# A change to a kernel

A Trainium2 kernel in raw Bass. Each change is traced through the code before it is run; then its result is given, and at the end why.

## The inputs

From the reference program:

~~~python
D_MODEL = 1024
BATCH = 1
SEQ = 256
DEPTH = 2
GRID_W = 64
CTX_LEN = 256
NORM_EPS = 1e-6
N_MOD = 6
MLA_HEADS = 8
MLA_NOPE = 64
MLA_ROPE = 32
MLA_V = 64
MLA_Q_LORA = 384
MLA_KV_LORA = 256
ROPE_THETA = 10000.0
Q_BLOCK = 128
ML_HEADS = 4
ML_QK = 32
ML_V = 64
ML_CHUNK = 64
RW_HEADS = 4
RW_N = 64
RW_W_LORA = 64
RW_A_LORA = 64
RW_G_LORA = 128
RW_LN_EPS = 64e-5
N_EXPERTS = 64
TOP_K = 8
N_GROUPS = 8
TOPK_GROUPS = 4
D_EXPERT = 256
D_SHARED = 256
ROUTED_SCALE = 2.5
MOE_BLOCK = 128
MLA_WIDTH = MLA_HEADS * MLA_V
ML_WIDTH = ML_HEADS * ML_V
RW_WIDTH = RW_HEADS * RW_N
N_BRANCHES = 3
MLA_IN = MLA_Q_LORA + MLA_KV_LORA + MLA_ROPE
ML_IN = 2 * ML_HEADS * ML_QK + 2 * ML_WIDTH + 4 * ML_HEADS
RW_IN = 3 * RW_WIDTH + 2 * RW_W_LORA + 2 * RW_A_LORA + RW_G_LORA
GATE_IN = N_BRANCHES * D_MODEL
D_IN = MLA_IN + ML_IN + RW_IN + GATE_IN
IN_SPLIT_IDX = (MLA_IN, MLA_IN + ML_IN, MLA_IN + ML_IN + RW_IN)
MLA_SPLIT_IDX = (MLA_Q_LORA, MLA_Q_LORA + MLA_KV_LORA)
~~~

The reference program's inputs, by name, type and shape:

~~~text
x: float32 [1, 256, 1024]
c: float32 [1, 1024]
ctx: float32 [1, 256, 1024]
c_ctx: float32 [1024]
w_mod: float32 [2, 1024, 6144]
b_mod: float32 [2, 6144]
g_mix: float32 [2, 1024]
g_ffn: float32 [2, 1024]
w_in: float32 [2, 1024, 5680]
g_cq: float32 [2, 384]
w_uq: float32 [2, 384, 768]
g_ckv: float32 [2, 256]
w_uk: float32 [2, 256, 512]
w_uv: float32 [2, 256, 512]
ml_b_i: float32 [2, 2, 4]
ml_b_f: float32 [2, 2, 4]
ml_g_norm: float32 [2, 256]
rw_mu: float32 [2, 1152]
rw_w0: float32 [2, 2, 256]
rw_w2: float32 [2, 2, 64, 256]
rw_a0: float32 [2, 2, 256]
rw_a2: float32 [2, 2, 64, 256]
rw_g2: float32 [2, 128, 256]
rw_k_k: float32 [2, 256]
rw_k_a: float32 [2, 256]
rw_r_k: float32 [2, 4, 64]
rw_lnx_w: float32 [2, 256]
rw_lnx_b: float32 [2, 256]
w_br_mla: float32 [2, 512, 1024]
w_br_ml: float32 [2, 256, 1024]
w_br_rw: float32 [2, 256, 1024]
w_out: float32 [2, 1024, 1024]
w_router: float32 [2, 1024, 64]
router_bias: float32 [2, 64]
w_e_gate: float32 [2, 64, 1024, 256]
w_e_up: float32 [2, 64, 1024, 256]
w_e_down: float32 [2, 64, 256, 1024]
w_s_gate: float32 [2, 1024, 256]
w_s_up: float32 [2, 1024, 256]
w_s_down: float32 [2, 256, 1024]
g_final: float32 [1024]
~~~

## The kernel

This version passes the check below. Parts that the changes do not touch are left out, as marked.

~~~python
from contextlib import ExitStack
import numpy as np
import concourse.bass as bass
from concourse import mybir
ALU = mybir.AluOpType
ACT = mybir.ActivationFunctionType
F32 = mybir.dt.float32
I32 = mybir.dt.int32
AX_X = mybir.AxisListType.X
P = 128
L = 2
D = 1024
KD = D // P
TC = 256
TX = 256
T = TC + TX
TT = T // P
EPS = 1e-6
HEADS, NOPE, ROPE, DV = 8, 64, 32, 64
QL, KVL = 384, 256
ATT_SCALE = float(NOPE + ROPE) ** -0.5
# ... lines 22 to 26 left out
E, TOPK, NG, TOPG = 64, 8, 8, 4
# ... lines 28 to 70 left out
CH_MLA, CH_UQ, CH_ML, CH_RW, CH_MERGE, CH_OUT = 12, 14, 15, 17, 20, 28
# ... lines 72 to 91 left out
for _name, _n in (("g_cq", 3), ("g_ckv", 2), ("ml_b", 1), ("ml_g", 2),
# ... lines 93 to 99 left out
for _name, _n in (("ident", 128), ("ones", 128), ("bd", 128), ("mlmask", 256), ("rwmask", 256), ("lev", 384),
                  ("reset", 512), ("cs", 512), ("sel", 1024), ("dup", 64), ("eye", 64), ("tri", 64), ("eps", 2), ("cond", 16),
# ... lines 102 to 109 left out
    def add(self, ins):
        self.n += 1
        ins.then_inc(self.sem, 1)
    def settle(self):
        self.eng.wait_ge(self.sem, self.n)
    def link(self, ins):
        self.add(ins)
        self.settle()
# ... lines 118 to 122 left out
def build(nc, xin, consts, smalls, wsm, wst, wexp, out):
    es = ExitStack()
    with es:
# ... lines 126 to 129 left out
        def signals(stage, **per_layer):
            return {n: sem(f"{stage}_{n}") for n in per_layer}, per_layer
        R = sb("resid", [P, KD, T])
        H = sb("normed", [P, KD, T])
# ... lines 134 to 138 left out
        MOD = sb("modv", [P, 48, 2])
# ... lines 140 to 142 left out
        A = sb("arena", [P, ARENA])
        ps = [es.enter_context(nc.psum_tensor(f"bank{i}", [P, 512], F32)) for i in range(8)]
        hx = [nc.dram_tensor(f"hidden_rows{l}", (TOKENS[l], D), F32, kind="Internal").ap() for l in range(L)]
        yrows = [nc.dram_tensor(f"expert_rows{l}", (TOKENS[l] * TOPK, D), F32, kind="Internal").ap() for l in range(L)]
        WK = sb("choice_weights", [P, TT, TOPK])
# ... lines 148 to 152 left out
        def cn(name, n, o=0):
            return CT[:, CN[name] + o:CN[name] + o + n]
        def sm(name, j=0, n=1):
            return S_[:, SM[name] + j:SM[name] + j + n]
        ident, ones, bd = cn("ident", P), cn("ones", P), cn("bd", P)
        def arena(at, *shape):
            n = int(np.prod(shape))
            v = A[:, at:at + n]
            if len(shape) == 2:
                v = v.rearrange("p (a b) -> p a b", b=shape[1])
            if len(shape) == 3:
                v = v.rearrange("p (a b c) -> p a b c", b=shape[1], c=shape[2])
            return v
        def in_slot(s):
            return W[:, s * CHUNK:(s + 1) * CHUNK]
        def chunk(j):
            return in_slot(j % RING)
# ... lines 170 to 175 left out
        NORM = dict(sq=KD, mm=1, rs=1, n=KD, h=2 * KD)
# ... lines 177 to 183 left out
        def norm_act_square(act, l, w, c0):
            for k in range(KD):
                nc.scalar.activation(SQ[:, k, c0:], R[:, k, c0:], ACT.Square).then_inc(norm["sq"], 1)
        def norm_pe(pe, l, w, c0):
            for k in range(KD):
                pe.wait_ge(norm["sq"], nth(w, l) * NORM["sq"] + k + 1)
                last = nc.tensor.matmul(ps[7][:, c0:], ones, SQ[:, k, c0:], start=(k == 0), stop=(k == KD - 1))
            last.then_inc(norm["mm"], 1)
        def norm_act_rs(act, ch, l, w, c0):
            act.wait_ge(norm["mm"], nth(w, l) * NORM["mm"] + 1)
            ch.link(nc.scalar.activation(RS[:, c0:], ps[7][:, c0:], ACT.Ln, scale=1.0 / D, bias=cn("eps", 1)))
            nc.scalar.activation(RS[:, c0:], RS[:, c0:], ACT.Exp, scale=-0.5).then_inc(norm["rs"], 1)
        def norm_dve(dve, l, w, c0):
            dve.wait_ge(norm["rs"], nth(w, l) * NORM["rs"] + 1)
            for k in range(KD):
                nc.vector.tensor_tensor(H[:, k, c0:], R[:, k, c0:], RS[:, c0:], ALU.mult).then_inc(norm["n"], 1)
        def norm_act_modulate(act, l, w, c0):
            v, shift = (0, 0) if w == "mix" else (1, 24)
            for k in range(KD):
                act.wait_ge(norm["n"], nth(w, l) * NORM["n"] + k + 1)
                for half in range(2):
                    if half * TC < c0:
                        continue
                    part = H[:, k, half * TC:(half + 1) * TC]
                    nc.scalar.activation(part, part, ACT.Identity, scale=AMX[:, v, k, half:half + 1],
                                                          bias=MOD[:, shift + k, half:half + 1]).then_inc(norm["h"], 1)
        def project(pe, bank, weights, j0, n):
            for k in range(KD):
                last = nc.tensor.matmul(bank, weights[:, k, j0:j0 + n], H[:, k, :], start=(k == 0), stop=(k == KD - 1))
            return last
        def cols(n, k):
            return chunk(n)[:, 0:CH_COLS[n]].rearrange("p (k m) -> p k m", k=k)
# ... lines 216 to 224 left out
        def mod_copy(act, l, j, row, bank):
            act.wait_ge(mod_mm, MOD_CHUNKS.index((l, j)) + 1)
            nc.scalar.activation(row[0:98, :], ps[bank][0:98, :], ACT.Copy).then_inc(mod_row, 1)
        def mod_turn(pe, l, j, i, row, bank):
            pe.wait_ge(mod_row, MOD_CHUNKS.index((l, j)) + 1)
            for m in range(4):
                at = (4 * i + m) * 2
                last = nc.tensor.matmul(ps[bank][:, at:at + 2], row[0:98, m * P:(m + 1) * P], cn("dup", 2)[0:98, :], start=True, stop=True)
            last.then_inc(mod_turned, 1)
        def mod_dve(dve, ch, chunks, bank):
            dve.wait_ge(mod_turned, MOD_CHUNKS.index(chunks[-1]) + 1)
            for i, (l, j) in enumerate(chunks):
                ch.add(nc.vector.tensor_tensor(MOD[:, 4 * j:4 * j + 4, :], ps[bank][:, 8 * i:8 * i + 8].rearrange("p (m c) -> p m c", c=2),
                                               bcast(cn("b_mod", 4, 48 * l + 4 * j), 2, 2), ALU.add))
            ch.settle()
            for l, j in chunks:
                for v, scale in ((0, 8), (1, 32)):
                    if j == scale // 4 + 1:
                        ch.link(nc.vector.scalar_tensor_tensor(AMX[:, v, :, :], MOD[:, scale:scale + KD, :], 1.0,
                                                               bcast(cn("g_norm", KD, 16 * l + 8 * v), 2, 2), ALU.add, ALU.mult))
        Z, ZSQ = arena(0, 5, T), arena(2560, 5, T)
# ... lines 246 to 315 stand in the diff
                pe.wait_ge(mla["pte"], l * MLA["pte"] + u + 1)
                if h % 2 == 0 and h >= 4 and q == units[0][1]:
                    pe.wait_ge(mla["oe"], l * MLA["oe"] + h // 2 - 1)
                for k in range(nk):
                    last = nc.tensor.matmul(ps[h // 2 % 2][64 * (h % 2):64 * (h % 2) + 64, q * P:(q + 1) * P],
# ... lines 321 to 351 stand in the diff
                nk = units[u][2]
# ... lines 353 to 388 stand in the diff
                nc.vector.tensor_copy(BR[:, j, c0:], ps[j % 2][:, c0:]).then_inc(mla["oe"], 1)
# ... lines 390 to 400 stand in the diff
        zq = [arena(at, T) for at in (0, 1024, 1536, 16448)]
        gI, gF, g1, g2_, gB, gA, gM = (arena(3072 + 512 * i, T) for i in range(7))
        gOne = arena(6656, T)
        RT = arena(7168, 3, T)
        VA = arena(8960, TT, MLH, P)
        cols_of = arena(11008, 2, TT, 64)
        Db = arena(11520, 3, T)
        dtmp = arena(13056, 2, TT, P)
        hd = [arena(14336 + 1024 * d, TT, MLH * ML_V) for d in range(2)]
        MbS = arena(17408, 2, T)
        Sb = arena(3072, 2, 1280)
        squares = arena(5632, TT, MLH * ML_V)
        dns, h_ms, h_rs = arena(16384, 2, TT), arena(16400, TT, MLH), arena(16416, TT, MLH)
        ml, ML = signals("ml", z=7, zm=1, zev=5, oev=2, vev=2, ab=1, ln=1, mb_in=1, e=2, ra=3, mb=8, mbs=8, dg=8,
                                                    qk=36, d=36, s=36, pv=8, h=8, hs=2, sq=2, rd=2, so=2, rs=1, hn=2, ht=2, out=2)
        QK_BANK, PV_BANK, MB_BANK = (2, 3, 4), (5, 6), (0, 1)
        V_W = ML_V + 1
        def pieces_ml(l):
            c0 = 0 if l == 0 else TC
            out_ = []
            for u in range(2 * MLH):
                if u < MLH:
                    per = [(s, s * P, T, s * P) for s in range(TT)]
                else:
                    per = [(1, 0, T, 128), (0, 0, 128, 0), (0, 256, 512, None), (3, 256, 512, 384), (2, 256, 384, 256)]
                at = 0
                for s, j0, j1, dg in per:
                    j0 = max(j0, c0)
                    dg = None if dg is not None and dg < c0 else dg
                    if j0 < j1:
                        out_.append((u, s, j0, j1, dg, at))
                        at += j1 - j0
            return out_
        def of_unit(l, u):
            return [(p, x) for p, x in enumerate(pieces_ml(l)) if x[0] == u]
        def ml_pe(pe, l):
            t0 = 0 if l == 0 else TC // P
# ... lines 438 to 442 left out
            pe.wait_ge(mla["oe"], l * MLA["oe"] + 4)
            for j in range(2):
                project(pe, ps[j][:, :], front, j * P, P).then_inc(ml["z"], 1)
            for t in range(TT):
                for k in range(KD):
                    last = nc.tensor.matmul(ps[2 + t // 2][:, (t % 2) * 256:(t % 2 + 1) * 256], H[:, k, t * P:(t + 1) * P], front[:, k, 256:512],
# ... lines 449 to 454 left out
            for i, row in enumerate((0, 2)):
                for t in range(TT):
                    last = nc.tensor.transpose(ps[7][:, (i * TT + t) * 64:(i * TT + t + 1) * 64], RT[0:64, row, t * P:(t + 1) * P], ident[0:64, 0:64])
            last.then_inc(ml["ra"], 1)
            project(pe, ps[5][:, :], tail, P, P).then_inc(ml["z"], 1)
            pe.wait_ge(ml["zev"], l * ML["zev"] + 5)
            def stabiliser(u):
                if u >= 2:
                    pe.wait_ge(ml["mbs"], l * ML["mbs"] + u - 1)
                nc.tensor.matmul(ps[MB_BANK[u % 2]][:, :], cn("sel", P, u * P), RT[:, 1, :], start=True, stop=True).then_inc(ml["mb"], 1)
            def qk(p, piece):
                u, s, j0, j1, dg, at = piece
# ... lines 467 to 469 left out
                elif p < 2:
# ... lines 471 to 473 left out
                nc.tensor.matmul(ps[QK_BANK[p % 3]][:, j0:j1], zk[:, s * P:(s + 1) * P], zq[h][:, j0:j1],
                                 start=True, stop=True).then_inc(ml["qk"], 1)
            def pv(u, t):
# ... lines 477 to 484 left out
                for n, (_, s, j0, j1, dg, at) in enumerate(seen):
                    c = at + t * P - j0
# ... lines 487 to 491 left out
            for u in range(2 * MLH):
                todo = list(range(t0, TT)) if u else []
                for n, (p, piece) in enumerate(of_unit(l, u)):
# ... lines 495 to 503 left out
        def ml_turn_back(pe, l):
            t0 = 0 if l == 0 else TC // P
            pe.wait_ge(ml["hn"], l * ML["hn"] + 2)
            for i in range(2):
                for t in range(t0, TT):
                    last = nc.tensor.transpose(ps[4 + i][:, t * P:(t + 1) * P], hd[0][:, t, i * P:(i + 1) * P], ident)
                last.then_inc(ml["ht"], 1)
        def ml_act(act, ch, l):
            act.wait_ge(ml["ab"], l * ML["ab"] + 1)
            ch.link(nc.scalar.activation(g1[0:64, :], gF[0:64, :], ACT.Abs))
            ch.link(nc.scalar.activation(g1[0:64, :], g1[0:64, :], ACT.Exp, scale=-1.0))
            nc.scalar.activation(g1[0:64, :], g1[0:64, :], ACT.Ln, bias=1.0).then_inc(ml["ln"], 1)
            act.wait_ge(ml["z"], l * ML["z"] + 2)
            act.wait_ge(ml["zm"], l * ML["zm"] + 1)
            for h in range(MLH):
                q = slice(32 * h, 32 * h + 32)
                nc.scalar.activation(zq[h][q, :], ps[0][q, :], ACT.Copy, scale=float(MLQK) ** -0.5).then_inc(ml["zev"], 1)
            act.wait_ge(ml["z"], l * ML["z"] + 3)
            nc.scalar.activation(zk, ps[1][:, :], ACT.Copy).then_inc(ml["zev"], 1)
            act.wait_ge(ml["mb_in"], l * ML["mb_in"] + 1)
            nc.scalar.activation(RT[0:32, 2, :], g2_[0:32, :], ACT.Exp, scale=-1.0).then_inc(ml["e"], 1)
            nc.scalar.activation(seg(RT[32:64, 2, :]), rev(g2_[32:64, :]), ACT.Exp, scale=-1.0).then_inc(ml["e"], 1)
            act.wait_ge(ml["z"], l * ML["z"] + 6)
            nc.scalar.activation(so[:, 0, :], ps[4][:, :], ACT.Copy).then_inc(ml["oev"], 1)
            act.wait_ge(ml["ra"], l * ML["ra"] + 2)
            nc.scalar.activation(cols_of[:, :, :, :], ps[7][:, :].rearrange("p (i t r) -> p i t r", i=2, t=TT), ACT.Copy).then_inc(ml["ra"], 1)
            act.wait_ge(ml["z"], l * ML["z"] + 7)
            nc.scalar.activation(so[:, 1, :], ps[5][:, :], ACT.Copy).then_inc(ml["oev"], 1)
            def stabiliser(u):
# ... lines 533 to 536 left out
                nc.scalar.activation(MbS[:, u % 2, :], ps[MB_BANK[u % 2]][:, :], ACT.Copy).then_inc(ml["mbs"], 1)
            stabiliser(0)
            act.wait_ge(ml["ra"], l * ML["ra"] + 3)
            for u in range(2 * MLH):
                d, h = divmod(u, MLH)
                for n, (p, (_, s, j0, j1, dg, at)) in enumerate(of_unit(l, u)):
# ... lines 543 to 547 left out
                    todo = [(Db[:, p % 3, x0:x1], MbS[:, u % 2, x0:x1], -1.0)
                            for x0, x1 in ([(j0, j1)] if dg is None else [(j0, dg), (dg + P, j1)]) if x0 < x1]
# ... lines 550 to 552 left out
                    for dst, src, scale in todo:
                        last = nc.scalar.activation(dst, src, ACT.Exp, scale=scale, bias=a)
# ... lines 555 to 560 left out
            for i, ts in enumerate(halves(l)):
                act.wait_ge(ml["hs"], l * ML["hs"] + i + 1)
                nc.scalar.activation(squares[:, ts, :], hd[0][:, ts, :], ACT.Square).then_inc(ml["sq"], 1)
            act.wait_ge(ml["rd"], l * ML["rd"] + 2)
            t0 = 0 if l == 0 else TC // P
            ch.link(nc.scalar.activation(h_rs[:, t0:, :], h_ms[:, t0:, :], ACT.Ln, scale=1.0 / ML_V, bias=cn("eps", 1)))
            nc.scalar.activation(h_rs[:, t0:, :], h_rs[:, t0:, :], ACT.Exp, scale=-0.5).then_inc(ml["rs"], 1)
# ... lines 568 to 574 left out
        def ml_dve(dve, ch, l):
# ... lines 576 to 608 left out
            def diagonals(u):
# ... lines 610 to 612 left out
                nc.vector.scalar_tensor_tensor(dtmp[:, u % 2, t0:, :], MbS[:, u % 2, c0:].rearrange("p (t m) -> p t m", m=P), -1.0,
                                               bcast(cn("mlmask", P, P * (u // MLH)), 1, nt), ALU.mult, ALU.add).then_inc(ml["dg"], 1)
# ... lines 615 to 628 left out
            for u in range(2 * MLH):
                for n, (p, (_, s, j0, j1, dg, at)) in enumerate(of_unit(l, u)):
# ... lines 631 to 634 left out
                    nc.vector.tensor_tensor(Sb[:, u % 2, at:at + j1 - j0], ps[QK_BANK[p % 3]][:, j0:j1], Db[:, p % 3, j0:j1], ALU.mult).then_inc(ml["s"], 1)
# ... lines 636 to 643 left out
            for i, ts in enumerate(halves(l)):
                dve.wait_ge(ml["sq"], l * ML["sq"] + i + 1)
                nc.vector.tensor_reduce(h_ms[:, ts, :], squares[:, ts, :].rearrange("p t (h v) -> p t h v", h=MLH), AX_X, ALU.add).then_inc(ml["rd"], 1)
            dve.wait_ge(ml["rs"], l * ML["rs"] + 1)
# ... lines 648 to 651 left out
            for i in range(2):
                dve.wait_ge(ml["so"], l * ML["so"] + i + 1)
                dve.wait_ge(ml["ht"], l * ML["ht"] + i + 1)
                nc.vector.scalar_tensor_tensor(BR[:, 4 + i, c0:], ps[4 + i][:, c0:], sm("ml_g", i), so[:, i, c0:], ALU.mult, ALU.mult).then_inc(ml["out"], 1)
# ... lines 656 to 662 left out
        NL, ZT, XT, X = ((arena(9224 + 512 * i, T), ring(512 * i, T)) for i in range(4))
# ... lines 664 to 699 left out
        def rw_pe(pe, l):
            for j in range(9):
# ... lines 702 to 704 left out
                if j >= 4:
                    pe.wait_ge(rw["zev"], l * RW["zev"] + j - 3)
# ... lines 707 to 834 left out
        def rw_act(act, ch, l):
            for j in range(9):
# ... lines 837 to 842 left out
                nc.scalar.activation(dst, ps[j % 4][:, :].rearrange("p (s t) -> p s t", s=2), ACT.Copy).then_inc(rw["zev"], 1)
# ... lines 844 to 847 left out
            nc.scalar.activation(YA[:, :, :], KK[:, :, :], ACT.Square).then_inc(rw["kc"], 1)
            act.wait_ge(rw["kc"], l * RW["kc"] + 4)
            ch.link(nc.scalar.activation(KDS[:, :, :], KDS[:, :, :], ACT.Ln))
            nc.scalar.activation(KDS[:, :, :], KDS[:, :, :], ACT.Exp, scale=-0.5).then_inc(rw["kc"], 1)
            for d in range(2):
                mods = late_mod(l, d)
                for pr in PAIRS:
                    act.wait_ge(rw["lr"], l * RW["lr"] + 4 * d + 2 * pr + 1)
                    nc.scalar.activation(sgm[pr], ps[2 * pr][:, :], ACT.Sigmoid, bias=sm("w0", 2 * d + pr)).then_inc(rw["sg"], 1)
                    act.wait_ge(rw["lr"], l * RW["lr"] + 4 * d + 2 * pr + 2)
                    nc.scalar.activation(aa[pr], ps[2 * pr + 1][:, :], ACT.Sigmoid, bias=sm("a0", 2 * d + pr)).then_inc(rw["sg"], 1)
                if d == 0:
                    for pr in PAIRS:
                        act.wait_ge(rw["tok"], l * RW["tok"] + pr + 1)
                        nc.scalar.activation(VT[pr][:, :, :], ps[4 + pr][:, :].rearrange("p (c f) -> p c f", c=NC), ACT.Copy).then_inc(rw["tokc"], 1)
                for pr in PAIRS:
                    act.wait_ge(rw["gc"], l * RW["gc"] + 2 * d + pr + 1)
                    nc.scalar.activation(ex1[pr], Gp[pr], ACT.Exp, scale=-DEC).then_inc(rw["ex"], 1)
                    nc.scalar.activation(ex2[pr], Gc[pr], ACT.Exp, scale=DEC).then_inc(rw["ex"], 1)
                    nc.scalar.activation(ex3[pr], Gc[pr], ACT.Exp, scale=-DEC).then_inc(rw["ex"], 1)
                mod_copy(act, *mods[0], LROW[0], ROWS_BANK)
                for pr in PAIRS:
                    act.wait_ge(rw["tok"], l * RW["tok"] + 2 * d + pr + 3)
                    for b, dst in enumerate((BT[pr], KT[pr])):
                        nc.scalar.activation(dst[:, :, :], ps[TOK_BANK[pr][b]][:, :].rearrange("p (c f) -> p c f", c=NC), ACT.Copy).then_inc(rw["tokc"], 1)
                for v in range(1, 6):
                    for pr in PAIRS:
                        act.wait_ge(rw["zt"], l * RW["zt"] + 12 * d + 2 * v + pr + 1)
                        nc.scalar.activation(ZT[pr], ps[4 + pr][:, :], ACT.Copy).then_inc(rw["ztc"], 1)
                    if v < len(mods):
                        mod_copy(act, *mods[v], LROW[v % 2], ROWS_BANK)
                for i, c in enumerate(ORDER[d]):
                    act.wait_ge(rw["step"], of_step(l, d, i, "rh", 0))
                    nc.scalar.activation(RH[0][:, i % 2, :], ps[RH_BANK[0]][:, 0:64], ACT.Copy, scale=-1.0).then_inc(rw["step0"], 1)
                    act.wait_ge(rw["step"], of_step(l, d, i, "uu", 0))
                    nc.scalar.activation(UU[0][:, i % 2, :], ps[UU_BANK[0]][:, 0:64], ACT.Copy).then_inc(rw["step0"], 1)
                    if i < NC - 1:
                        act.wait_ge(rw["step"], of_step(l, d, i, "sn", 0))
                        pl = c * C + (C - 1 if d == 0 else 0)
                        nc.scalar.activation(ST[0][:, (i + 1) % 2, :], ps[SN_BANK[0]][:, 0:64], ACT.Copy, scale=ex3[0][:, pl:pl + 1]).then_inc(rw["step0"], 1)
            for pr in range(2):
                act.wait_ge(rw["yd"], l * RW["yd"] + pr + 1)
                nc.scalar.activation(sq_[pr], YA[:, pr, :], ACT.Square).then_inc(rw["yq"], 1)
            for pr in range(2):
                act.wait_ge(rw["ys"], l * RW["ys"] + pr + 1)
                ch.link(nc.scalar.activation(sq_[pr], ps[4 + pr][:, :], ACT.Ln, scale=1.0 / RN, bias=cn("eps", 1, 1)))
                nc.scalar.activation(sq_[pr], sq_[pr], ACT.Exp, scale=-0.5).then_inc(rw["yr"], 1)
        def rw_dve(dve, ch, l):
# ... lines 896 to 899 left out
            for j in range(9):
                z = ZP[:, j % 2, :].rearrange("p (s t) -> p s t", s=2)
                dve.wait_ge(rw["zev"], l * RW["zev"] + j + 1)
# ... lines 903 to 923 left out
            for d in range(2):
# ... lines 925 to 930 left out
                for pr in PAIRS:
# ... lines 932 to 941 left out
                    dve.wait_ge(rw["ex"], l * RW["ex"] + 6 * d + 3 * pr + 3)
# ... lines 943 to 947 left out
                def blocks(v, pr):
                    nc.vector.tensor_tensor(by_chunk(NL[pr]), MB[pr][:, :, 0:64], bcast(cn("lev", 64, 64 * v), 1, NC), ALU.mult).then_inc(rw["nl"], 1)
# ... lines 950 to 958 left out
                for pr in PAIRS:
                    dve.wait_ge(rw["nl"], l * RW["nl"] + 12 * d + pr + 1)
                    nc.vector.tensor_tensor(by_chunk(X[pr]), bcast(cn("eye", 64), 1, NC), by_chunk(NL[pr]), ALU.subtract).then_inc(rw["xd"], 1)
                for pr in PAIRS:
                    dve.wait_ge(rw["zt"], l * RW["zt"] + 12 * d + pr + 1)
                    dve.wait_ge(rw["xd"], x_is(l, d, 0, pr))
                    nc.vector.tensor_tensor(by_chunk(XT[pr]), bcast(cn("eye", 64), 1, NC), by_chunk(ps[4 + pr][:, :]), ALU.subtract).then_inc(rw["xd"], 1)
# ... lines 966 to 1107 left out
        def ro_pe(pe, l):
# ... lines 1109 to 1126 left out
                    nc.tensor.matmul(ps[2][:, t * E:(t + 1) * E], cn("before", P) if u == t else ones, r_sel[:, u, :],
                                     start=(u == t0), stop=(u == t))
# ... lines 1129 to 1134 left out
            nc.tensor.matmul(ps[1][:, E:2 * E], ones[0:E, :], r_beats[0:E, :], start=True, stop=True).then_inc(ro["ranked"], 1)
# ... lines 1136 to 1145 left out
            nc.tensor.matmul(ps[3][:, 7 * E:8 * E], ones[0:E, :], r_cnt[0:E, :], start=True, stop=True).then_inc(ro["ranked"], 1)
            shared_gate_up(pe, l, 1)
        def ro_act(act, l):
# ... lines 1149 to 1153 left out
            for n, t in enumerate(range(t0, TT)):
                for half in range(2):
# ... lines 1156 to 1158 left out
                    nc.scalar.activation(HTB[:, n % 2, half * 512:(half + 1) * 512], ps[4 + 2 * (n % 2) + half][:, :],
                                         ACT.Copy).then_inc(ro["hc"], 1)
        def ro_dve(dve, ch, l):
# ... lines 1162 to 1204 left out
            col = slice(0, E)
# ... lines 1206 to 1210 left out
            ch.link(V.tensor_tensor(r_ties[col, :], r_ties[col, :], cn("before", E)[col, :], ALU.mult))
            V.tensor_tensor(r_beats[col, :], r_beats[col, :], r_ties[col, :], ALU.add).then_inc(ro["rk"], 1)
# ... lines 1213 to 1222 left out
            V.tensor_scalar(r_tab[col, 4, :], ident[col, 0:E], r_n[col, 0:1], None, ALU.mult).then_inc(ro["rk"], 1)
# ... lines 1224 to 1254 left out
            for i, (t, k) in enumerate(chosen):
                ch.add(V.scalar_tensor_tensor(r_junk[:, i % 2, :], r_cs[:, t, :], float(k + 1), r_at[:, t, :], ALU.is_equal, ALU.mult,
                                              accum_out=r_dk[:, t, k:k + 1]))
# ... lines 1258 to 1282 left out
            V.tensor_scalar(r_cnt[col, :], ident[col, 0:E], r_n[col, 1:2], None, ALU.mult).then_inc(ro["rk"], 1)
# ... lines 1284 to 1288 left out
        def choice_weights(ch, l, part):
# ... lines 1290 to 1298 left out
            else:
                chosen = [(t, k) for t in range(t0, TT) for k in range(TOPK)]
                for i, (t, k) in enumerate(chosen[(part - 1) * len(chosen) // 2:part * len(chosen) // 2]):
                    ch.link(V.scalar_tensor_tensor(r_junk[:, i % 2, :], r_cs[:, t, :], float(k + 1), r_wt[:, t, :], ALU.is_equal, ALU.mult,
                                                   accum_out=WK[:, t, k:k + 1]))
# ... lines 1304 to 1472 left out
        def px_pe(pe, l, before):
# ... lines 1474 to 1565 left out
            for n, t in enumerate(tiles):
                pe.wait_ge(cb["c"], l * CB["c"] + TOPK * (n + 1))
                for m in range(KD):
                    last = nc.tensor.matmul(ps[m][:, t * P:(t + 1) * P], ACC[:, t, m * P:(m + 1) * P], ident, start=False, stop=(n == len(tiles) - 1))
# ... lines 1570 to 1572 left out
        def px_act(act, l, before):
# ... lines 1574 to 1579 left out
            def copy_rows(s):
                return nc.scalar.activation(XT_[:, s, 0:4 * P], ps[0][:, :], ACT.Copy)
            def sigmoid(s):
                return nc.scalar.activation(SG[:, s, :], ps[2 + s][:, 0:2 * P], ACT.Sigmoid)
            def copy_hidden(s):
                return nc.scalar.activation(HDT[:, s, :], ps[4][:, 0:2 * P], ACT.Copy)
            def copy_out(s):
                return nc.scalar.activation(YB[s][:, 0:512], ps[5][:, :], ACT.Copy)
# ... lines 1588 to 1627 left out
        def px_dve(dve, ch, l, before):
# ... lines 1629 to 1632 left out
            def add_to_residual(m, c0):
                for half in range(c0 // TC, 2):
                    part = slice(half * TC, (half + 1) * TC)
# ... lines 1636 to 1689 left out
                dve.wait_ge(tl["pool"], n * 2 + (l + 1))
                copy_out(U % 4).then_inc(tl["dve"], 1)
            for j in range(2 * len(tiles)):
                t = tiles[j // 2]
                past = 4 if l else 0
                dve.wait_ge(g_got[j % 2], 16 * (past + j // 2 + 1))
                for k in range(4):
                    wk = WK[:, t, (j % 2) * 4 + k:(j % 2) * 4 + k + 1]
                    if k == 0 and j % 2 == 0:
                        V.tensor_scalar(ACC[:, t, :], GB[:, 0, k, :], wk, None, ALU.mult).then_inc(cb["c"], 1)
                    else:
                        dve.wait_ge(cb["c"], l * CB["c"] + j * 4 + k)
                        V.scalar_tensor_tensor(ACC[:, t, :], GB[:, j % 2, k, :], wk, ACC[:, t, :], ALU.mult, ALU.add).then_inc(cb["c"], 1)
            for m in range(KD):
                dve.wait_ge(cb["flip"], l * CB["flip"] + m + 1)
                add_to_residual(m, c0).then_inc(sh["res"], 1)
# ... lines 1706 to 1712 stand in the diff
        for m in range(KD):
            released[CH_MERGE + m] = (mg["b"], MG["b"], 3 * (m + 1))
        def wait_released(sp, l, j):
            before = slot_before(l, j)
            if j in (CH_MERGE + 2, CH_MERGE + 3):
                sp.wait_ge(rw["y"], (l + 1) * RW["y"])
            if before and before[-1][1] < N_MOD_CH:
                sp.wait_ge(mod_mm, MOD_CHUNKS.index(before[-1]) + 1)
            elif before:
                used, per_layer, k = released[before[-1][1]]
                sp.wait_ge(used, before[-1][0] * per_layer + k)
        block = es.enter_context(nc.Block())
        @block.sync
        def _(sp):
            sp.dma_start(CT[:, :], consts).then_inc(consts_in, 16)
            sp.dma_start(XS[:, :, :], xin.rearrange("(t p) d -> p t d", p=P)).then_inc(x_moved, 16)
# ... lines 1729 to 1747 left out
        def _(pe):
            pe.wait_ge(consts_in, 16)
            pe.wait_ge(x_moved, 16)
            for k in range(KD):
                for t in range(TT):
                    last = nc.tensor.transpose(ps[k][:, t * P:(t + 1) * P], XS[:, t, k * P:(k + 1) * P], ident)
# ... lines 1754 to 1756 left out
            for l in range(L):
# ... lines 1758 to 1769 left out
                norm_pe(pe, l, "ffn", 0 if l == 0 else TC)
                ro_pe(pe, l)
                done = px_pe(pe, l, done)
            norm_pe(pe, 0, "fin", TC)
            for k in range(KD):
# ... lines 1775 to 1777 left out
                for t in range(2):
                    last = nc.tensor.transpose(ps[k % 4][:, t * P:(t + 1) * P], H[:, k, TC + t * P:TC + (t + 1) * P], ident)
                last.then_inc(flipped, 1)
        @block.scalar
        def _(act):
            ch = Chain(act, act_sem)
            act.wait_ge(consts_in, 16)
            nc.scalar.activation(COND[:, :, :], cn("cond", 16).rearrange("p (k c) -> p k c", c=2), ACT.Sigmoid).then_inc(cond_ready, 1)
            for k in range(0, KD, 2):
                act.wait_ge(flipped, k + 1)
                nc.scalar.activation(R[:, k, :], ps[k][:, :], ACT.Copy).then_inc(flip_copied, 1)
            act.wait_ge(flip_copied, KD)
            done = 0
            for l in range(L):
# ... lines 1792 to 1804 left out
                c0 = 0 if l == 0 else TC
# ... lines 1806 to 1811 left out
            norm_act_square(act, 0, "fin", TC)
            norm_act_rs(act, ch, 0, "fin", TC)
        @block.vector
        def _(dve):
            ch = Chain(dve, dve_sem)
            dve.wait_ge(cond_ready, 1)
            nc.vector.tensor_tensor(COND[:, :, :], COND[:, :, :], cn("cond", 16).rearrange("p (k c) -> p k c", c=2), ALU.mult).then_inc(cond_ready, 1)
# ... lines 1819 to 1822 left out
            for l in range(L):
# ... lines 1824 to 1831 left out
                norm_dve(dve, l, "ffn", 0 if l == 0 else TC)
                ro_dve(dve, ch, l)
                done = px_dve(dve, ch, l, done)
            dve.wait_ge(norm["rs"], nth("fin", 0) + 1)
            for k in range(KD):
                nc.vector.scalar_tensor_tensor(H[:, k, TC:], R[:, k, TC:], cn("g_final", 1, k), RS[:, TC:], ALU.mult, ALU.mult).then_inc(norm["n"], 1)
# ... lines 1838 to 1840 left out
def constants(c, c_ctx, g_final, b_mod, g_mix, g_ffn):
# ... lines 1842 to 1845 left out
    put("ident", np.eye(P, dtype=np.float32))
    put("ones", np.ones((P, P), np.float32))
# ... lines 1848 to 1858 left out
    cos, sin = np.ones((ROPE, T), np.float32), np.zeros((ROPE, T), np.float32)
    for a in range(2):
        for b in range(2):
            rows = slice(a * 16 + b * 8, a * 16 + b * 8 + 8)
            cos[rows, TC:] = np.cos(ang[:, a, :]).T
            sin[rows, TC:] = np.sin(ang[:, a, :]).T * (1 if b else -1)
    put("cs", np.concatenate([cos, sin, cos, sin], 0))
# ... lines 1866 to 1869 left out
    put("dup", (i[:, None] % 32 == i[None, :64] % 32).astype(np.float32))
# ... lines 1871 to 1873 left out
    put("eps", np.tile(np.array([[EPS, RW_EPS]], np.float32), (P, 1)))
# ... lines 1875 to 1892 left out
def lay_out(q):
# ... lines 1894 to 1900 left out
    for l in range(L):
        def col(name, v):
# ... lines 1903 to 1920 left out
        mla = np.concatenate([w[:, 0:640], small], 1)
# ... lines 1922 to 1925 left out
        uq = q["w_uq"][l].reshape(QL, HEADS, NOPE + ROPE)
        uq = np.concatenate([uq, uq[:, :, NOPE:][:, :, swap]], 2).reshape(QL, HEADS * P)
# ... lines 1928 to 1961 left out
~~~

## The check

Each version is built for the chip and then run in the instruction-level simulator with its race detector on. The run must end, and the outputs must be finite and agree with the reference within bounds. A version can fail by a data race, a semaphore race, a deadlock, NaN or inf, wrong values, a read of memory that it has not written, or a refusal by the build. The simulator fills memory that was never written with NaN and refuses most reads of bytes that still belong to an earlier tile.

## Change 1, to the kernel above

~~~diff
--- before.py
+++ after.py
@@ -246,70 +246,82 @@
         KP = arena(5120, T)
         RSL = arena(5632, 2, T)
         qT, kT, vtok = arena(6656, HEADS, T), arena(10752, HEADS, T), arena(14848, TT, HEADS * DV)
-        Pb, PT = arena(0, 2, 512), arena(1024, 2, 512)
+        Pb, PT = arena(0, 4, 512), arena(2048, 2, 512)
+        SCORE_BANK, FLIP_BANK = (6, 7, 2, 5), (3, 4)
         st_nm, st_sum, st_rec = arena(16896, 64), arena(16960, 64), arena(17024, 64)
-        mla, MLA = signals("mla", z=6, zev=5, kr=3, ss=2, rs=2, zn=5, p=20, qe=8, kve=12,
+        mla, MLA = signals("mla", z=6, zev=5, kr=3, ss=2, rs=2, zn=5, p=16, pe=16,
                                                       s=32, nm=32, ex=32, pn=32, t=32, pte=32, o=32, oe=4)
         def units_mla(l):
             return [(h, q, 2 if q < 2 else 4) for h in range(HEADS) for q in range(4) if l == 0 or q >= 2]
+        def queries_from(l):
+            return 0 if l == 0 else TC
         def mla_pe(pe, l):
-            for j in range(6):
+            q0 = queries_from(l)
+            def latent(j):
                 n = CH_MLA + j // 4
                 if j % 4 == 0:
                     wait_chunk(pe, l, n)
                 w = chunk(n).rearrange("p (k m) -> p k m", k=KD) if j < 4 else \
                     chunk(n)[:, 0:2048].rearrange("p (k m) -> p k m", k=KD)
+                c0 = q0 if j < 3 else 0
                 for k in range(KD):
                     if j == 0:
                         pe.wait_ge(norm["h"], nth("mix", l) * NORM["h"] + 2 * k + 2)
-                    last = nc.tensor.matmul(ps[j][:, :], w[:, k, (j % 4) * P:(j % 4 + 1) * P], H[:, k, :], start=(k == 0), stop=(k == KD - 1))
+                    last = nc.tensor.matmul(ps[j][:, c0:], w[:, k, (j % 4) * P:(j % 4 + 1) * P], H[:, k, c0:], start=(k == 0), stop=(k == KD - 1))
                 last.then_inc(mla["z"], 1)
-            pe.wait_ge(mla["kr"], l * MLA["kr"] + 1)
-            nc.tensor.matmul(ps[5][64:128, :], cn("dup", 64)[0:64, :], KP[0:64, :], start=True, stop=True).then_inc(mla["kr"], 1)
-            for g, (j0, j1) in enumerate(((0, 3), (3, 5))):
+            def mean_square(g, j0, j1):
+                c0 = q0 if g == 0 else 0
                 pe.wait_ge(mla["zev"], l * MLA["zev"] + j1)
                 for j in range(j0, j1):
-                    last = nc.tensor.matmul(ps[6 + g][:, :], ones, ZSQ[:, j, :], start=(j == j0), stop=(j == j1 - 1))
+                    last = nc.tensor.matmul(ps[6 + g][:, c0:], ones, ZSQ[:, j, c0:], start=(j == j0), stop=(j == j1 - 1))
                 last.then_inc(mla["ss"], 1)
-            pe.wait_ge(mla["zn"], l * MLA["zn"] + 5)
-            ukv = chunk(CH_MLA + 1)[:, 2048:4096].rearrange("p (a k m) -> p a k m", a=2, k=2)
+            for j in range(4):
+                latent(j)
+            mean_square(0, 0, 3)
+            latent(4)
+            latent(5)
+            mean_square(1, 3, 5)
             wait_chunk(pe, l, CH_UQ)
             uq = cols(CH_UQ, 3)
-            for j in range(20):
-                if j >= 13:
-                    pe.wait_ge(mla["kve"], l * MLA["kve"] + j - 5 - 7)
-                elif j >= 5:
-                    pe.wait_ge(mla["qe"], l * MLA["qe"] + j - 4)
+            ukv = chunk(CH_MLA + 1)[:, 2048:4096].rearrange("p (a k m) -> p a k m", a=2, k=2)
+            pe.wait_ge(mla["zn"], l * MLA["zn"] + 3)
+            for j in range(16):
+                if j >= 5:
+                    pe.wait_ge(mla["pe"], l * MLA["pe"] + j - 4)
+                if j == 8:
+                    pe.wait_ge(mla["zn"], l * MLA["zn"] + 5)
                 if j < 8:
                     for k in range(3):
-                        last = nc.tensor.matmul(ps[j % 5][:, :], uq[:, k, j * P:(j + 1) * P], Z[:, k, :], start=(k == 0), stop=(k == 2))
-                elif j < 16:
+                        last = nc.tensor.matmul(ps[j % 5][:, q0:], uq[:, k, j * P:(j + 1) * P], Z[:, k, q0:], start=(k == 0), stop=(k == 2))
+                elif j < 12:
                     for k in range(2):
-                        last = nc.tensor.matmul(ps[j % 5][0:64, :], ukv[:, 0, k, (j - 8) * 64:(j - 7) * 64], Z[:, 3 + k, :],
-                                                start=(k == 0), stop=(k == 1))
+                        last = nc.tensor.matmul(ps[j % 5][:, :], ukv[:, 0, k, (j - 8) * P:(j - 7) * P], Z[:, 3 + k, :], start=(k == 0), stop=(k == 1))
                 else:
-                    t = j - 16
+                    t = j - 12
                     for k in range(2):
                         last = nc.tensor.matmul(ps[j % 5][:, :], Z[:, 3 + k, t * P:(t + 1) * P], ukv[:, 1, k, :],
                                                 start=(k == 0), stop=(k == 1))
                 last.then_inc(mla["p"], 1)
+                if j == 0:
+                    pe.wait_ge(mla["kr"], l * MLA["kr"] + 1)
+                    nc.tensor.matmul(ps[5][64:128, :], cn("dup", 64)[0:64, :], KP[0:64, :], start=True, stop=True).then_inc(mla["kr"], 1)
             pe.wait_ge(mla["kr"], l * MLA["kr"] + 3)
-            pe.wait_ge(mla["kve"], l * MLA["kve"] + 12)
+            pe.wait_ge(mla["pe"], l * MLA["pe"] + 16)
             units = units_mla(l)
             U = len(units)
             def score(u):
                 h, q, nk = units[u]
-                if u >= 2:
-                    pe.wait_ge(mla["ex"], l * MLA["ex"] + u - 1)
-                nc.tensor.matmul(ps[6 + u % 2][:, 0:nk * P], qT[:, h, q * P:(q + 1) * P], kT[:, h, 0:nk * P],
-                                              start=True, stop=True).then_inc(mla["s"], 1)
+                if u >= 4:
+                    pe.wait_ge(mla["ex"], l * MLA["ex"] + u - 3)
+                nc.tensor.matmul(ps[SCORE_BANK[u % 4]][:, 0:nk * P], qT[:, h, q * P:(q + 1) * P], kT[:, h, 0:nk * P],
+                                 start=True, stop=True).then_inc(mla["s"], 1)
             def flip(u):
                 h, q, nk = units[u]
                 pe.wait_ge(mla["pn"], l * MLA["pn"] + u + 1)
                 if u >= 2:
                     pe.wait_ge(mla["pte"], l * MLA["pte"] + u - 1)
                 for k in range(nk):
-                    last = nc.tensor.transpose(ps[3 + u % 2][:, k * P:(k + 1) * P], Pb[:, u % 2, k * P:(k + 1) * P], ident)
+                    last = nc.tensor.transpose(ps[FLIP_BANK[u % 2]][:, k * P:(k + 1) * P], Pb[:, u % 4, k * P:(k + 1) * P], ident)
                 last.then_inc(mla["t"], 1)
             def weigh(u):
                 h, q, nk = units[u]
@@ -321,31 +333,46 @@
                                             vtok[:, k, h * DV:(h + 1) * DV], PT[:, u % 2, k * P:(k + 1) * P],
                                             start=(k == 0), stop=(k == nk - 1))
                 last.then_inc(mla["o"], 1)
-            score(0)
+            for u in range(3):
+                score(u)
             for u in range(U):
-                if u + 1 < U:
-                    score(u + 1)
+                if u + 3 < U:
+                    score(u + 3)
                 flip(u)
-                if u >= 1:
-                    weigh(u - 1)
+                if u >= 2:
+                    weigh(u - 2)
+            weigh(U - 2)
             weigh(U - 1)
         def mla_act(act, ch, l):
-            for j in range(5):
+            q0 = queries_from(l)
+            def square(j):
+                c0 = q0 if j < 3 else 0
                 act.wait_ge(mla["z"], l * MLA["z"] + j + 1)
-                ch.add(nc.scalar.activation(Z[:, j, :], ps[j][:, :], ACT.Copy))
-                nc.scalar.activation(ZSQ[:, j, :], ps[j][:, :], ACT.Square).then_inc(mla["zev"], 1)
+                ch.add(nc.scalar.activation(Z[:, j, c0:], ps[j][:, c0:], ACT.Copy))
+                nc.scalar.activation(ZSQ[:, j, c0:], ps[j][:, c0:], ACT.Square).then_inc(mla["zev"], 1)
+            def root(g, n):
+                c0 = q0 if g == 0 else 0
+                act.wait_ge(mla["ss"], l * MLA["ss"] + g + 1)
+                ch.link(nc.scalar.activation(RSL[:, g, c0:], ps[6 + g][:, c0:], ACT.Ln, scale=1.0 / n, bias=cn("eps", 1)))
+                nc.scalar.activation(RSL[:, g, c0:], RSL[:, g, c0:], ACT.Exp, scale=-0.5).then_inc(mla["rs"], 1)
+            for j in range(4):
+                square(j)
+            root(0, QL)
+            square(4)
+            root(1, KVL)
             act.wait_ge(mla["kr"], l * MLA["kr"] + 2)
             nc.scalar.activation(kT[64:128, :, :], bcast(ps[5][64:128, :], 1, HEADS), ACT.Copy).then_inc(mla["kr"], 1)
-            for g, n in enumerate((QL, KVL)):
-                act.wait_ge(mla["ss"], l * MLA["ss"] + g + 1)
-                ch.link(nc.scalar.activation(RSL[:, g, :], ps[6 + g][:, :], ACT.Ln, scale=1.0 / n, bias=cn("eps", 1)))
-                nc.scalar.activation(RSL[:, g, :], RSL[:, g, :], ACT.Exp, scale=-0.5).then_inc(mla["rs"], 1)
-            for j in range(8, 20):
+            for j in range(8, 16):
                 act.wait_ge(mla["p"], l * MLA["p"] + j + 1)
-                if j < 16:
-                    nc.scalar.activation(kT[0:64, j - 8, :], ps[j % 5][0:64, :], ACT.Copy).then_inc(mla["kve"], 1)
+                if j < 12:
+                    for odd in range(2):
+                        last = nc.scalar.activation(kT[0:64, 2 * (j - 8) + odd, :], ps[j % 5][64 * odd:64 * odd + 64, :], ACT.Copy)
+                        if odd:
+                            last.then_inc(mla["pe"], 1)
+                        else:
+                            ch.add(last)
                 else:
-                    nc.scalar.activation(vtok[:, j - 16, :], ps[j % 5][:, :], ACT.Copy).then_inc(mla["kve"], 1)
+                    nc.scalar.activation(vtok[:, j - 12, :], ps[j % 5][:, :], ACT.Copy).then_inc(mla["pe"], 1)
             units = units_mla(l)
             U = len(units)
             def copy_flipped(u):
@@ -353,36 +380,43 @@
                 act.wait_ge(mla["t"], l * MLA["t"] + u + 1)
                 if u >= 2:
                     act.wait_ge(mla["o"], l * MLA["o"] + u - 1)
-                nc.scalar.activation(PT[:, u % 2, 0:nk * P], ps[3 + u % 2][:, 0:nk * P], ACT.Copy).then_inc(mla["pte"], 1)
+                nc.scalar.activation(PT[:, u % 2, 0:nk * P], ps[FLIP_BANK[u % 2]][:, 0:nk * P], ACT.Copy).then_inc(mla["pte"], 1)
             for u in range(U):
                 nk = units[u][2]
                 act.wait_ge(mla["nm"], l * MLA["nm"] + u + 1)
+                if u >= 4:
+                    act.wait_ge(mla["t"], l * MLA["t"] + u - 3)
+                nc.scalar.activation(Pb[:, u % 4, 0:nk * P], ps[SCORE_BANK[u % 4]][:, 0:nk * P], ACT.Exp,
+                                     bias=st_nm[:, u:u + 1], accum_out=st_sum[:, u:u + 1]).then_inc(mla["ex"], 1)
                 if u >= 2:
-                    act.wait_ge(mla["t"], l * MLA["t"] + u - 1)
-                nc.scalar.activation(Pb[:, u % 2, 0:nk * P], ps[6 + u % 2][:, 0:nk * P], ACT.Exp,
-                                                   bias=st_nm[:, u:u + 1], accum_out=st_sum[:, u:u + 1]).then_inc(mla["ex"], 1)
-                if u >= 1:
-                    copy_flipped(u - 1)
+                    copy_flipped(u - 2)
+            copy_flipped(U - 2)
             copy_flipped(U - 1)
         def mla_dve(dve, ch, l):
+            q0 = queries_from(l)
+            def scaled(j):
+                g, col = (0, sm("g_cq", j)) if j < 3 else (1, sm("g_ckv", j - 3))
+                c0 = q0 if g == 0 else 0
+                dve.wait_ge(mla["rs"], l * MLA["rs"] + g + 1)
+                nc.vector.scalar_tensor_tensor(Z[:, j, c0:], Z[:, j, c0:], col, RSL[:, g, c0:], ALU.mult, ALU.mult).then_inc(mla["zn"], 1)
+            for j in range(3):
+                scaled(j)
             dve.wait_ge(mla["z"], l * MLA["z"] + 6)
             nc.vector.tensor_tensor(KP[0:64, :], ps[5][0:64, :], cn("cs", T)[0:64, :], ALU.mult).then_inc(mla["kr"], 1)
-            for j in range(5):
-                g, col = (0, sm("g_cq", j)) if j < 3 else (1, sm("g_ckv", j - 3))
-                dve.wait_ge(mla["rs"], l * MLA["rs"] + g + 1)
-                nc.vector.scalar_tensor_tensor(Z[:, j, :], Z[:, j, :], col, RSL[:, g, :], ALU.mult, ALU.mult).then_inc(mla["zn"], 1)
+            for j in range(3, 5):
+                scaled(j)
             for h in range(HEADS):
                 dve.wait_ge(mla["p"], l * MLA["p"] + h + 1)
-                ch.add(nc.vector.tensor_scalar(qT[0:64, h, :], ps[h % 5][0:64, :], ATT_SCALE, None, ALU.mult))
-                nc.vector.scalar_tensor_tensor(qT[64:128, h, :], ps[h % 5][64:128, :], ATT_SCALE,
-                                                             cn("cs", T)[64:128, :], ALU.mult, ALU.mult).then_inc(mla["qe"], 1)
+                ch.add(nc.vector.tensor_scalar(qT[0:64, h, q0:], ps[h % 5][0:64, q0:], ATT_SCALE, None, ALU.mult))
+                nc.vector.scalar_tensor_tensor(qT[64:128, h, q0:], ps[h % 5][64:128, q0:], ATT_SCALE,
+                                               cn("cs", T)[64:128, q0:], ALU.mult, ALU.mult).then_inc(mla["pe"], 1)
             units = units_mla(l)
             U, per = len(units), len(units) // 4
             def normalise(u):
                 nk = units[u][2]
                 dve.wait_ge(mla["ex"], l * MLA["ex"] + u + 1)
                 ch.link(nc.vector.reciprocal(st_rec[:, u:u + 1], st_sum[:, u:u + 1]))
-                nc.vector.tensor_scalar(Pb[:, u % 2, 0:nk * P], Pb[:, u % 2, 0:nk * P], st_rec[:, u:u + 1], None, ALU.mult).then_inc(mla["pn"], 1)
+                nc.vector.tensor_scalar(Pb[:, u % 4, 0:nk * P], Pb[:, u % 4, 0:nk * P], st_rec[:, u:u + 1], None, ALU.mult).then_inc(mla["pn"], 1)
             def pair_out(j):
                 c0 = units[0][1] * P
                 dve.wait_ge(mla["o"], l * MLA["o"] + per * (j + 1))
@@ -390,11 +424,11 @@
             for u in range(U):
                 nk = units[u][2]
                 dve.wait_ge(mla["s"], l * MLA["s"] + u + 1)
-                nc.vector.tensor_reduce(st_nm[:, u:u + 1], ps[6 + u % 2][:, 0:nk * P], AX_X, ALU.max, negate=True).then_inc(mla["nm"], 1)
+                nc.vector.tensor_reduce(st_nm[:, u:u + 1], ps[SCORE_BANK[u % 4]][:, 0:nk * P], AX_X, ALU.max, negate=True).then_inc(mla["nm"], 1)
                 if u >= 1:
                     normalise(u - 1)
-                if u >= per + 2 and (u - 2) % per == 0:
-                    pair_out((u - 2) // per - 1)
+                if u >= per + 3 and (u - 3) % per == 0:
+                    pair_out((u - 3) // per - 1)
             normalise(U - 1)
             pair_out(3)
         zk, so = arena(512, T), arena(2048, 2, T)
@@ -1706,7 +1740,7 @@
             return rest + before if l else rest
         XS = arena(0, TT, D)
         OUT = arena(8192, TX // P, D)
-        released = {CH_MLA: (mla["z"], MLA["z"], 4), CH_MLA + 1: (mla["p"], MLA["p"], 20), CH_UQ: (mla["p"], MLA["p"], 8),
+        released = {CH_MLA: (mla["z"], MLA["z"], 4), CH_MLA + 1: (mla["p"], MLA["p"], 16), CH_UQ: (mla["p"], MLA["p"], 8),
                     CH_ML: (ml["z"], ML["z"], 5), CH_ML + 1: (ml["z"], ML["z"], 7),
                     CH_RW: (rw["z"], RW["z"], 4), CH_RW + 1: (rw["z"], RW["z"], 8), CH_RW + 2: (rw["z"], RW["z"], 9),
                     CH_OUT: (mg["o"], MG["o"], 4), CH_OUT + 1: (mg["o"], MG["o"], 8)}
~~~

### Trace

1. The hunks in order.
 - Buffers: `Pb` becomes 4×512 at 0..2047 and `PT` moves to 2048..3071; `SCORE_BANK` is (6,7,2,5) and `FLIP_BANK` is (3,4).
 - Signals: `qe=8` and `kve=12` merge into `pe=16`; `p` falls from 20 to 16.
 - `mla_pe`: latents and squares are interleaved, and query columns start at `q0`. Projections become 8 q, 4 paired k and 4 v, over banks j%5. The `kr` matmul follows j=0. Scores run three ahead and `weigh` two behind.
 - `mla_act`: `square` and `root` are interleaved, paired k copies go to `kT`, and there are four Pb slots.
 - `mla_dve`: `scaled` is split around KP; q evictions increment `pe`; `pair_out` comes one unit later.
 - `released`: CH_MLA+1 at p = 16.

2. Arena. Z spans 0..2559 and ZSQ 2560..5119. Can the new Pb or PT overwrite live Z or ZSQ? The first Exp needs `nm`, hence `s`. The first score follows `pe.wait_ge(mla["pe"], ... + 16)`, and all sixteen evictions imply that every projection has read Z. ZSQ was consumed before `ss` 2, which leads to `rs`, then `zn` 5, then those projections. PT ends at 3072, short of KP at 5120. The overlap is closed.

3. Latents. At j=0..3 ACT writes Z and ZSQ; `mean_square(0,0,3)` waits `zev` 3. `root(0)` waits `ss` 1 and its `ch.link` settles the Z copies 0..3 before `rs` 1. `scaled(0..2)` waits `rs` 1. `latent(4)` and `latent(5)` wait on no eviction, so PE reaches `mean_square(1,3,5)`, whose `zev` 5 follows `square(4)`. There is no cycle. In layer 1, q0=256: Z, ZSQ and RSL for j<3 are written and read only in columns 256..511, and qT likewise, because units there have q>=2.

4. Projection banks 0..4. j=0..4 overwrite the latent banks after `zev` 5, which is attached to the Square following the Copy from the same bank; the Trainium skill states strict FIFO for ScalarE. Bank 5: the `kr` matmul waits kr 1 (KP written) and targets partitions 64:128; ACT reads it after kr 2. KP needs `z` 6, already issued. This part ends without a fault.

5. The merged counter, taken by its increments. DVE: `nc.vector.scalar_tensor_tensor(qT[64:128, h, q0:], ...).then_inc(mla["pe"], 1)` for h=0..7. ACT: `last.then_inc(mla["pe"], 1)` for j=8..11, and the vtok copy for j=12..15. PE: `if j >= 5: pe.wait_ge(mla["pe"], l * MLA["pe"] + j - 4)`. Layer 0 by hand:
 - j=5 waits 1 and reuses bank 0, read by DVE for h=0. Only DVE can have incremented, since ACT needs `p` 9.
 - j=8 waits 4 and reuses bank 3, read for h=3. `p` 9 does not exist yet, so 4 means h=0..3.
 - j=9 waits 5 and reuses bank 4, read by DVE for h=4. By now j=8 has run and `p` may be 9.

6. Can ACT add the fifth count before DVE finishes h=4? ACT's prerequisites for j=8 are kr 2 and `p` 9. kr 2 came from the matmul after j=0, and ACT's own kT broadcast precedes. Neither requires h=4. PE's extra wait at j=8, `zn` 5, is produced by `scaled(3)` and `scaled(4)`, which DVE issues before the head loop, so it carries nothing about the heads. DVE h=4 needs only `p` 5 and runs in DVE's own time.

 So values 0..3 from DVE plus ACT's j=8 give 5, the wait passes, and the j=9 matmul writes bank 4 while qT head 4 may still be reading it. The Trainium skill says the engines are independent and ordered only through semaphores. Two engines thus increment one counter with no order between them, and the wait for 5 can be met by either's increment.

7. Does a later line restore the order? At j=10, wait 6 can be h=0..4 plus ACT 8, while bank 0 was last read by h=5. At j=13 the wait is 9 and bank 3 was last used by j=8. The count could be all eight DVE increments and one from ACT, or seven and two, the latter still including ACT's first. Only the final wait for 16 is unambiguous, and it comes after these writes. The removed pair had separate counters, `qe` for j=5..12 and `kve` from 13. The suspicion stands.

8. Attention pipeline. Score u waits `ex` u-3, which is Exp(u-4), same bank. Exp u waits `t` u-3, which is flip(u-4), same Pb slot. `copy_flipped(u)` waits `o` u-1, which is weigh(u-2), same PT slot. flip(u) waits `pte` u-1, which is copy(u-2). First trip: scores 0..2 issue, then score(3) after its predecessors in bank 5 are released by kr 3. A middle trip, PE u=10: score(13) waits ex 10, flip(10), weigh(8); ACT needs only scores already issued. Last: U=32, weigh(30) and weigh(31) follow.

9. `pair_out`, layer 0, per=8: it fires at u=11, 19, 27 and waits `o` 8, 16, 24. At DVE u=11 it needs weigh(7), which PE issues in trip 9 after flip(9), needing normalise(9) from DVE trip 10. weigh(16) needs `oe` 1, given at DVE 11. Layer 1, per=4, fires at 7, 11, 15. No deadlock.

10. Paired k: columns (j-8)*128 hold two heads; the odd half is copied from PSUM 64:128 to `kT[0:64]`. The Trainium skill does not say whether ScalarE may shift partitions between input and output. `released` with 16 matches the new `p` count.

11. Weighing: the deciding place is `pe` at j=9, with ACT and DVE increments unordered and a wait that either can satisfy. The data conflict in bank 4 follows from that same semaphore fault, so the semaphore race is the expected first report, with a data race next. The partition shift is a lesser doubt. The forecast is a semaphore race.

Verdict before the run: it fails with a semaphore race (chance of passing: 5 in 100).

### Result

The version failed with a semaphore race.

~~~text
SemaphoreRace: Activation (I-15966) increments semaphore 127:mla_pe from 8 to 9 and is not ordered after PE (I-5514)'s wait for it >= 5, which can be met by DVE (I-18547) (incremented it to 5) and also by this update: on hardware the wait may pass after either.
~~~

## Trying a fix

Steps 5 and 6 found this. PE's wait for 5 is the one at j=9 in layer 0; DVE's increment to 5 is head 4, and Activation's 8 to 9 is its j=8 copy. Each engine needs its own counter, for j=10 to 12 too.

~~~diff
--- before.py
+++ after.py
@@ -250,5 +250,5 @@
         SCORE_BANK, FLIP_BANK = (6, 7, 2, 5), (3, 4)
         st_nm, st_sum, st_rec = arena(16896, 64), arena(16960, 64), arena(17024, 64)
-        mla, MLA = signals("mla", z=6, zev=5, kr=3, ss=2, rs=2, zn=5, p=16, pe=16,
+        mla, MLA = signals("mla", z=6, zev=5, kr=3, ss=2, rs=2, zn=5, p=16, qe=8, kve=8,
                                                       s=32, nm=32, ex=32, pn=32, t=32, pte=32, o=32, oe=4)
         def units_mla(l):
@@ -287,6 +287,8 @@
             pe.wait_ge(mla["zn"], l * MLA["zn"] + 3)
             for j in range(16):
-                if j >= 5:
-                    pe.wait_ge(mla["pe"], l * MLA["pe"] + j - 4)
+                if j >= 13:
+                    pe.wait_ge(mla["kve"], l * MLA["kve"] + j - 12)
+                elif j >= 5:
+                    pe.wait_ge(mla["qe"], l * MLA["qe"] + j - 4)
                 if j == 8:
                     pe.wait_ge(mla["zn"], l * MLA["zn"] + 5)
@@ -307,5 +309,5 @@
                     nc.tensor.matmul(ps[5][64:128, :], cn("dup", 64)[0:64, :], KP[0:64, :], start=True, stop=True).then_inc(mla["kr"], 1)
             pe.wait_ge(mla["kr"], l * MLA["kr"] + 3)
-            pe.wait_ge(mla["pe"], l * MLA["pe"] + 16)
+            pe.wait_ge(mla["kve"], l * MLA["kve"] + 8)
             units = units_mla(l)
             U = len(units)
@@ -369,9 +371,9 @@
                         last = nc.scalar.activation(kT[0:64, 2 * (j - 8) + odd, :], ps[j % 5][64 * odd:64 * odd + 64, :], ACT.Copy)
                         if odd:
-                            last.then_inc(mla["pe"], 1)
+                            last.then_inc(mla["kve"], 1)
                         else:
                             ch.add(last)
                 else:
-                    nc.scalar.activation(vtok[:, j - 12, :], ps[j % 5][:, :], ACT.Copy).then_inc(mla["pe"], 1)
+                    nc.scalar.activation(vtok[:, j - 12, :], ps[j % 5][:, :], ACT.Copy).then_inc(mla["kve"], 1)
             units = units_mla(l)
             U = len(units)
@@ -410,5 +412,5 @@
                 ch.add(nc.vector.tensor_scalar(qT[0:64, h, q0:], ps[h % 5][0:64, q0:], ATT_SCALE, None, ALU.mult))
                 nc.vector.scalar_tensor_tensor(qT[64:128, h, q0:], ps[h % 5][64:128, q0:], ATT_SCALE,
-                                               cn("cs", T)[64:128, q0:], ALU.mult, ALU.mult).then_inc(mla["pe"], 1)
+                                               cn("cs", T)[64:128, q0:], ALU.mult, ALU.mult).then_inc(mla["qe"], 1)
             units = units_mla(l)
             U, per = len(units), len(units) // 4
~~~

DVE alone raises qe and Activation alone kve, eight times a layer. The waits for qe 1 to 8 at j=5 to 12 and for kve 1 to 3 at j=13 to 15 name the last reader of each bank. Before the scores, qe 8 is already known and kve 8 completes the evictions. The semaphore total returns to the working version's. The remaining risk is a second fault in the reordered banks or the partition-shifted key copies, though the recounted waits look complete. Chance of passing: 85 in 100.

The patched version passed the check.

The run confirms that separate counters remove the reported race and that no second fault shows in the check; the patched version was not run on a chip. The patch cures the fault and gives up only the merged counter, no overlap. "Each engine needs its own counter" is too strong: ordering Activation's increments after DVE's eight would also do. The hunks were not tested singly.

## Why change 1 failed

Where every increment is 1, as here, a wait for a count that leaves out another engine's increment vouches for one engine's work only if that increment is ordered after the wait, or after the increments that it counts. Activation's was ordered after neither. This is the checker's rule; its message states the missing order after the wait, and that either increment can meet it. Before the change, `qe` and `kve` kept the two engines' counts apart.

A chip could be harmed, though no run shows it: if ACT's count came first, PE could write the bank during DVE's read. The Trainium skill's PSUM page says such an overlap raises `PSUM_COLLISION`, with mostly wrong reads.

The trace in hindsight. Steps 5 and 6 decided it, and they hold.

Step 7, "Only the final wait for 16 is unambiguous", is too strong: step 5 itself shows that the waits for 1 to 4 at j=5..8 are met by DVE alone.

Step 8, "ACT needs only scores already issued", is false. `ex` 10 is Exp(9), which waits `t` 6 and follows copy_flipped(6), which waits `t` 7 and `o` 5. PE issued those flips and weighs before trip 10, so the absence of a cycle holds.

Step 10's partition shift remains in the patched version, so the check accepts it; the chip is not settled.

To carry over. When two semaphores incremented by different engines are merged into one, check for every wait whether the other engine's increments can arrive before it passes and make up the count.
